# A change to a kernel

A Trainium2 kernel in raw Bass. Each change is traced through the code before it is run; then its result is given, and at the end why.

## The inputs

From the reference program:

~~~python
D_MODEL = 1024
BATCH = 1
SEQ = 1024
DEPTH = 1
HEAD_DIM = 64
BLK = 128
CONV_CH = D_MODEL // 4
CONV_K = 31
SWA_HEADS = 4
SWA_KV_HEADS = 2
SWA_WINDOW = 128
RET_HEADS = 4
RET_QK = 64
RET_V = 128
NSA_HEADS = 4
NSA_CMP_LEN = 32
NSA_CMP_STRIDE = 16
NSA_CMP_HIDDEN = 256
NSA_SLC_LEN = 64
NSA_TOPN = 8
NSA_WINDOW = 512
NSA_FORCE = 1e4
N_EXPERTS = 64
TOP_K = 6
N_GROUPS = 8
TOPK_GROUPS = 4
D_EXPERT = D_MODEL // 4
ROUTE_SCALE = 2.5
MOE_BLK = 128
N_BRANCH = 4
ALPHA = (2 * DEPTH) ** 0.25
BETA = (8 * DEPTH) ** -0.25
LN_EPS = 1e-5
NEG_INF = -1e30
IN_WIDTHS = (
    2 * CONV_CH,
    SWA_HEADS * HEAD_DIM, SWA_KV_HEADS * HEAD_DIM, SWA_KV_HEADS * HEAD_DIM,
    RET_HEADS * RET_QK, RET_HEADS * RET_QK, RET_HEADS * RET_V, RET_HEADS * RET_V,
    NSA_HEADS * HEAD_DIM,
    HEAD_DIM, HEAD_DIM, HEAD_DIM, HEAD_DIM, HEAD_DIM, HEAD_DIM,
    3 * NSA_HEADS,
    N_BRANCH * D_MODEL,
)
kernel_name = 'hybrid_conv_swa_retention_nsa_moe_deepnorm'
~~~

The reference program's inputs, by name, type and shape:

~~~text
x: float32 [1, 1024, 1024]
w_in: float32 [1, 1024, 7308]
conv_dw: float32 [1, 31, 256]
conv_db: float32 [1, 256]
conv_ln_g: float32 [1, 256]
conv_ln_b: float32 [1, 256]
swa_sink: float32 [1, 4]
ret_gn_g: float32 [1, 512]
ret_gn_b: float32 [1, 512]
nsa_pe_k: float32 [1, 32, 64]
nsa_w1_k: float32 [1, 2048, 256]
nsa_w2_k: float32 [1, 256, 64]
nsa_pe_v: float32 [1, 32, 64]
nsa_w1_v: float32 [1, 2048, 256]
nsa_w2_v: float32 [1, 256, 64]
p_conv: float32 [1, 256, 1024]
p_swa: float32 [1, 256, 1024]
p_ret: float32 [1, 512, 1024]
p_nsa: float32 [1, 256, 1024]
w_out: float32 [1, 1024, 1024]
ln1_g: float32 [1, 1024]
ln1_b: float32 [1, 1024]
router_w: float32 [1, 64, 1024]
router_b: float32 [1, 64]
moe_wg: float32 [1, 64, 1024, 256]
moe_wu: float32 [1, 64, 1024, 256]
moe_wd: float32 [1, 64, 256, 1024]
sh_wg: float32 [1, 1024, 256]
sh_wu: float32 [1, 1024, 256]
sh_wd: float32 [1, 256, 1024]
ln2_g: float32 [1, 1024]
ln2_b: float32 [1, 1024]
~~~

## The kernel

This version passes the check below. Parts that the changes do not touch are left out, as marked.

~~~python
from contextlib import ExitStack
import numpy as np
import concourse.bass as bass
from concourse import mybir
F32, F32R, I32, BF16 = mybir.dt.float32, mybir.dt.float32r, mybir.dt.int32, mybir.dt.bfloat16
ALU, ACT, AX = mybir.AluOpType, mybir.ActivationFunctionType, mybir.AxisListType
P = 128
D = 1024
S = 1024
KD = D // P
NT = S // P
HALF = 512
CONV_K, CONV_C = 31, 2
DH = 64
NCMP, CMP_LEN, CMP_STRIDE, CMP_HID = 63, 32, 16, 256
NSLC, SLC = 16, 64
E, NG, TOPG, TOPK, FE = 64, 8, 4, 6, 256
EG = E // NG
ALPHA = float(2 ** 0.25)
EPS = 1e-5
ROUTE = 2.5
BIG = 1e33
NEG = -1e30
SLOPES = [2.0 ** -(i + 1) for i in range(8)]
# ... lines 25 to 30 stand in the diff
            'sh_wg', 'sh_wu', 'sh_wd', 'ln2_g', 'ln2_b']
O_CONV, O_SQ, O_SK, O_SV, O_RQ, O_RK, O_RV, O_RG, O_NQ = 0, 512, 768, 896, 1024, 1280, 1536, 2048, 2560
O_KC, O_KS, O_VS, O_KW, O_VW, O_GT, O_MG = 2816, 2944, 3008, 3072, 3136, 3200, 3212
def constants():
    q = np.arange(P)[:, None].astype(np.float64)
    out = {}
    out['ident'] = np.eye(P)
    j = np.arange(1024)[None, :]
    d = q + 896 - j
    out['dist_sel'] = np.where(d >= 0, d, BIG)
    j = np.arange(640)[None, :]
    d = q + 512 - j
# ... lines 43 to 87 left out
def chunk_list():
# ... lines 89 to 96 left out
    gates = [('merge', (j, b), one(O_MG + b * D + j * P)) for j in range(KD) for b in range(4)]
# ... lines 98 to 249 left out
        self.eng, self.sem, self.n = eng, sem, 0
# ... lines 251 to 254 left out
def front(nc, d, c_ap, c_at, yt, gates, y_done, half_merged, wo_in, piece_in, sem, keep):
    with ExitStack() as ctx:
        work_at = (nc.sbuf_base + 31) // 32 * 32
        def sb(name, shape, dt=F32):
            return ctx.enter_context(nc.sbuf_tensor(name, shape, dt))
# ... lines 260 to 288 left out
        eps = sb('eps', [P, 1])
        bank = [ctx.enter_context(nc.psum_tensor(f'a_bank{i}', [P, HALF], F32)) for i in range(8)]
# ... lines 291 to 298 left out
        x_nat = view(reg_a, 0, NT, D)
# ... lines 300 to 386 left out
        def raw_total(c):
            return sum(16 * len(CHUNKS[k][2]) for k in range(c % 2, c + 1, 2))
# ... lines 389 to 756 left out
        def _(act):
            order = Order(act, act_order)
            def half(c, h):
                kind, i, _ = CHUNKS[c]
                act.wait_ge(half_done, 2 * c + h + 1)
                if kind == 'merge':
# ... lines 763 to 765 left out
                    order.after(act.activation(gate_out[:, m % 2, :], bank[h][:, :], ACT.Tanh, scale=0.5))
# ... lines 767 to 779 left out
                if kind == 'kskw':
                    cols = slice(h * HALF, (h + 1) * HALF)
                    act.activation(k_slc[0:64, cols], bank[h][0:64, :], ACT.Copy)
                    act.activation(k_win[64:128, cols], bank[h][64:128, :], ACT.Copy).then_inc(half_out, 1)
                    return
                f, kw = (ACT.Tanh, dict(scale=0.5)) if kind in ('conv_gate', 'gate') else (ACT.Copy, {})
                act.activation(home(c, h), bank[h][:, :], f, **kw).then_inc(half_out, 1)
            for item in SCHEDULE:
                what = item[0]
                if item == ('xt', 4):
                    act.wait_ge(w_first_in, 16 * len(CHUNKS[0][2]))
                    act.activation(w_hi[:, 0, 0:4, :], w_raw[:, 0, 0:4, :], ACT.Copy).then_inc(w_first_hi, 1)
                if item == ('xt', 8):
                    act.wait_ge(w_in_s[0], raw_total(0))
                    act.activation(w_hi[:, 0, 4:8, :], w_raw[:, 0, 4:8, :], ACT.Copy).then_inc(w_hi_ready, 1)
                if item == ('mm', 2):
                    act.wait_ge(w_in_s[1], raw_total(1))
                    act.activation(w_hi[:, 1, :, :], w_raw[:, 1, :, :], ACT.Copy).then_inc(w_hi_ready, 1)
# ... lines 798 to 802 left out
                elif what == 'xt':
# ... lines 804 to 806 left out
                    act.activation(x_hi[:, k, h * HALF:(h + 1) * HALF], bank[2 + g % 4][:, :], ACT.Copy
                                   ).then_inc(x_hi_ready, 1)
                elif what == 'conv_var':
                    act.wait_ge(eps_ready, 1)
                    act.wait_ge(conv_var_done, 1)
                    for h in range(2):
                        ins = act.activation(conv_r[:, h * HALF:(h + 1) * HALF], bank[4 + h][:, :], ACT.Sqrt,
                                             bias=eps[:, 0:1])
# ... lines 815 to 818 left out
                elif what == 'ret_a':
# ... lines 820 to 825 left out
                    act.activation(v_n[:, s, :, :], T[:, 0:2 * P], ACT.Copy)
                    act.activation(RET[pair]['g'][:, :, n * P:(n + 1) * P],
                                   T[:, 2 * P:4 * P].rearrange('p (e c) -> p e c', e=2), ACT.Copy).then_inc(ret_v_out, 1)
                elif what == 'ret_norm':
                    pair = item[1]
                    act.wait_ge(ret_v_out, NT * (pair + 1))
                    act.activation(RET[pair]['th'], RET[pair]['g'], ACT.Tanh, scale=0.5).then_inc(ret_th, 1)
                    act.wait_ge(ret_mv, pair + 1)
                    act.activation(o_rstd[:, :], o_mv[:, :, 1], ACT.Sqrt, bias=eps[:, 0:1]).then_inc(ret_sd, 1)
                elif what == 'fill':
# ... lines 836 to 843 left out
                    elif kind == 'gate':
                        act.activation(gate_n[:, :, :], B[:, 0:96].rearrange('p (n g) -> p n g', n=NT), ACT.Copy, scale=0.5,
                                       bias=0.5).then_inc(fill_out, 1)
# ... lines 847 to 858 left out
                    act.activation(out, src, ACT.Copy).then_inc(fill_out, 1)
                elif what == 'out':
# ... lines 861 to 866 left out
                    act.activation(out_t[:, n % 2], bank[7][:, 256 * (n % 2):256 * (n % 2) + 256], ACT.Copy
                                   ).then_inc(tile_out, 1)
                elif what == 'exp':
# ... lines 870 to 875 left out
                    if pr['kind'] == 'swa':
                        act.activation(e_sink[:, s:s + 1], sink8[:, h:h + 1], ACT.Exp, scale=0.125,
                                       bias=m_neg[:, s:s + 1])
                    act.activation(soft[s][:, 0:L], soft[s][:, 0:L], ACT.Exp, scale=0.125, bias=m_neg[:, s:s + 1],
                                   accum_out=den[:, s:s + 1]).then_inc(exp_done, 1)
# ... lines 881 to 885 left out
                elif what == 'hidden_t':
                    act.wait_ge(hid_t_done, 1)
                    act.activation(hid[:, :, 0:NCMP],
                                   bank[2][:, 0:256].rearrange('p (j c) -> p j c', j=4)[:, :, 0:NCMP], ACT.Copy
                                   ).then_inc(hid_out, 1)
                elif what == 'compress':
                    act.wait_ge(cmp_done, 1)
                    act.activation(k_cmp[:, 0:NCMP], bank[3][:, 0:NCMP], ACT.Copy)
                    act.activation(v_cmp[0:NCMP, :], bank[4][0:NCMP, 0:DH], ACT.Copy).then_inc(cmp_out, 1)
                elif what == 'cmp_score':
                    n = item[1]
                    act.wait_ge(cmax_done, n + 1)
                    act.activation(cs[:, n % 2, :, :], cs[:, n % 2, :, :], ACT.Exp, scale=0.125).then_inc(cexp_done, 1)
            for i in range(2):
                act.wait_ge(gate_stored[i], 16 * len(gate_index))
            def p_high(j):
# ... lines 902 to 904 left out
                act.activation(p_hi[j % 2][:, :, :], p_raw[j % 2][:, :, :], ACT.Copy).then_inc(p_hi_ready, 1)
            for i, (a, b, cols) in enumerate(PIECES):
# ... lines 907 to 911 left out
                act.activation(y_hi[i // 4][:, a:b, :], y_raw(a, b, cols), ACT.Copy).then_inc(y_hi_ready, 1)
# ... lines 913 to 915 left out
        def _(dve):
            order = Order(dve, dve_order)
            dve.memset(eps[:, :], EPS).then_inc(eps_ready, 1)
            dve.memset(state[:, :, :], 0.0).then_inc(state_zero, 1)
            order.after(dve.memset(conv_h[:, :, 0:CONV_K - 1], 0.0))
            for item in SCHEDULE:
# ... lines 922 to 995 left out
                elif what == 'ret_b':
# ... lines 997 to 1009 left out
                    for e in range(2):
                        dve.bn_stats(o_stats[:, e * NT + n, :], O[:, e * P:(e + 1) * P])
                    dve.tensor_copy(R['v'][:, :, n * P:(n + 1) * P],
                                    O[:, 0:2 * P].rearrange('p (e c) -> p e c', e=2)).then_inc(ret_state, 1)
                elif what == 'ret_norm':
# ... lines 1015 to 1017 left out
                    for j in range(16):
                        ins = dve.bn_aggr(o_mv[:, j, :], o_stats[:, j, :])
# ... lines 1020 to 1163 left out
def back(nc, d, c_at, merged, w_out, work, rings_at, half_merged, wo_in, piece_in, consts_moe, x1d, acc, acc_odd, x1, out, sem):
    with ExitStack() as ctx:
        def sb(name, shape, dt=F32):
            return ctx.enter_context(nc.sbuf_tensor(name, shape, dt))
        x1_n = x1[:, 0:NT * D].rearrange('p (n d) -> p n d', d=D)
        x1_t = x1[:, NT * D + NU * D:2 * NT * D].rearrange('p (t k c) -> p t k c', t=NU, c=P)
        spare = x1[:, 2 * NT * D:2 * NT * D + 2048]
# ... lines 1171 to 1176 left out
        x1_late = sb('x1_late', [P, NT - NU, KD, P])
        assert nc.sbuf_base == late_at + 4 * (NT - NU) * D
        turned_x1 = lambda t: x1_t[:, t, :, :] if t < NU else x1_late[:, t - NU, :, :]
        bank = [ctx.enter_context(nc.psum_tensor(f'e_bank{i}', [P, HALF], F32)) for i in range(8)]
        s_gu = sh[:, 0:4096].rearrange('p (k f) -> p k f', k=KD)
# ... lines 1182 to 1187 left out
        norm1 = sb('norm1', [P, 2 * D])
        g1, b1 = norm1[:, 0:D], norm1[:, D:2 * D]
# ... lines 1190 to 1192 left out
        r_nat, r_t = x1_n[0:E, NT - 1, :], sb('r_t', [P, KD, E])
        eps = sb('b_eps', [P, 1])
        stats, mv, sd = sb('ln_stats', [P, 2, 2, 6]), sb('ln_mv', [P, 2, 2]), sb('ln_sd', [P, 2])
        w_gu = nc.alloc_sbuf_tensor_at('w_gu', [P, 4, 2, KD, FE], F32, offset=rings_at)
        w_d = nc.alloc_sbuf_tensor_at('w_d', [P, 4, 2, D], F32, offset=rings_at + 4 * 2 * KD * S)
# ... lines 1198 to 1200 left out
        tail_gu = w_gu[:, 0, :, :, :].rearrange('p m k f -> p (m k f)').rearrange('p (k f) -> p k f', k=KD)
        tail_d = w_gu[:, 1, 0, :, :].rearrange('p k f -> p (k f)').rearrange('p (k n) -> p k n', k=2)
        d_hi, d_lo, h_hi, h_lo = (nc.alloc_sbuf_tensor_at(name, [P, 2, n], F32R, offset=sh_at + at) for name, n, at in (
            ('d_hi', D, 0), ('d_lo', D, 8 * D), ('h_hi', P, 16 * D), ('h_lo', P, 16 * D + 8 * P)))
        d_hi, d_lo, h_hi, h_lo = d_hi[:, :, :], d_lo[:, :, :], h_hi[:, :, :], h_lo[:, :, :]
        work_at, spare_at = rings_at - 4 * KD * S, rings_at + 4 * (KD * S + 2 * NT * D)
        u_hi = nc.alloc_sbuf_tensor_at('u_hi', [P, 2, 2, 2, FE], F32R, offset=work_at + 4 * 6 * D)
        x_hi = nc.alloc_sbuf_tensor_at('x_g_hi', [P, 2, KD, P], F32R, offset=work_at + 4 * 2 * D)
        x_lo = nc.alloc_sbuf_tensor_at('x_g_lo', [P, 4, P], F32R, offset=sh_at + 16 * D + 16 * P)
        u_lo = [nc.alloc_sbuf_tensor_at(f'u_lo{j}', [P, 2, 2, FE], F32R, offset=at) for j, at in enumerate(
            (sh_at + 20 * D, spare_at))]
        x_gt = work[:, 2048:4096].rearrange('p (s k c) -> p s k c', s=2, c=P)
        wo_hi = nc.alloc_sbuf_tensor_at('wo_hi', [P, 4, D], F32R, offset=rings_at + 4 * 2 * KD * S)
# ... lines 1214 to 1219 stand in the diff
        assert nc.sbuf_base == zero_at + 4 * D
        zero = nc.alloc_sbuf_tensor_at('zero', [P, D], F32, offset=zero_at)[:, :]
        mask, run, pos = (spare[:, 512 * i:512 * (i + 1)].rearrange('p (n e) -> p n e', n=NT) for i in range(3))
        small = lambda at, width: spare[:, 1536 + at:1536 + at + width]
        biased, t8, cand, cut, gate_w = small(0, E), small(64, E), small(128, E + 2), small(194, E + 2), small(260, E)
        gs, cut_g, top_g, top, g_sum = small(324, 12), small(336, 12), small(348, 8), small(356, 8), small(364, 1)
        steps = work[:, 0:512].rearrange('p (e s) -> p e s', s=8)
        info = sb('info', [P, NT, E, 6], BF16)
        table, ends = sb('table', [1, 2 * MAXB + 1], I32), sb('ends', [1, E], I32)
        words = sb('words', [1, MAXB - 4], I32)
        table_f, words_f = work[0:1, 3072:3072 + 2 * MAXB], work[0:1, 3072 + 2 * MAXB:3072 + 3 * MAXB - 4]
        found, idx_f = sb('found', [P, 2, 6]), sb('idx_f', [P, 1])
        row_gate = sb('row_gate', [P, 4])
        idx_kept, idx, idx_out = sb('idx_kept', [P, 2], I32), sb('idx', [P, 2], I32), sb('idx_out', [P, 2], I32)
# ... lines 1234 to 1239 stand in the diff
        r_tr, r_ready, c_order, eps_set = sem('r_tr'), sem('r_ready'), sem('c_order'), sem('b_eps_set')
        mix_done, xa_ready, mv_done, sd_done, pre_read, x1_done = (sem('mix_done'), sem('xa_ready'), sem('mv_done'),
                                                                   sem('sd_done'), sem('pre_read'), sem('x1_done'))
        x1_tr, x1_t_out, router_done, x1_stored = sem('x1_tr'), sem('x1_t_out'), sem('router_done'), sem('x1_stored')
        scored, tail_in = sem('scored'), sem('tail_in')
        wo_hi_ready, wo_lo_ready, m_hi_ready, m_lo_ready = (
            sem(n) for n in ('wo_hi_ready', 'wo_lo_ready', 'm_hi_ready', 'm_lo_ready'))
        d_hi_ready, d_lo_ready, h_hi_ready = sem('d_hi_ready'), sem('d_lo_ready'), sem('h_hi_ready')
        zero_set, zero_in = sem('zero_set'), sem('zero_in')
        scattered = [sem('scattered0'), sem('scattered1')]
        odd_in = [sem(f'odd_in{t}') for t in range(NT)]
# ... lines 1251 to 1255 left out
        s_silu, s_h, s_ht, s_ht_out, s_down, s_y, s_acc_ready = (
            sem(n) for n in ('s_silu', 's_h', 's_ht', 's_ht_out', 's_down', 's_y', 's_acc_ready'))
        acc_in = [sem('acc_in0'), sem('acc_in1')]
        x_scaled, acc_rest, last_done = sem('x_scaled'), sem('acc_rest'), sem('last_done')
# ... lines 1260 to 1262 left out
        oh_ready, idx_done, idx_ready, xt_done, xgt_ready, sg_ready, h_ready, ht_done, ht_ready, \
            y_act, gathers, so_ready = (
                sem(n) for n in ('oh_ready', 'idx_done', 'idx_ready', 'xt_done', 'xgt_ready', 'sg_ready',
                                 'h_ready', 'ht_done', 'ht_ready', 'y_act', 'gathers', 'so_ready'))
        scale_done, normed, gained = sem('scale_done'), sem('normed'), sem('gained')
        ln_in2, mv_done2, sd_done2, row_done, out_stored, f_order = (
            sem(n) for n in ('ln_in2', 'mv_done2', 'sd_done2', 'row_done', 'out_stored', 'f_order'))
        block = ctx.enter_context(nc.Block())
        CREDIT = ((gu_blocks, 2), (d_blocks, 2), (h_ready, 2), (ht_done, 2), (y_act, 1), (xt_done, 1),
# ... lines 1272 to 1279 left out
        def up_weights(slot, j):
            return w_gu[:, bass.ds(slot, 1), :, 4 + 2 * j:6 + 2 * j, :].rearrange('p a m k f -> p (a m) (k f)')
# ... lines 1282 to 1284 left out
        def _(sp):
            def load_up(e, s):
                for m, name in enumerate(('moe_wg', 'moe_wu')):
                    sp.dma_start(w_gu[:, s, m, :, :].rearrange('p k f -> p (k f)'),
# ... lines 1289 to 1314 left out
            sp.dma_start(x1_n[:, 0, :], d['x'][0, 0:P, :]).then_inc(x_in[0], 16)
            sp.dma_start(g1, d['ln1_g'].broadcast_to([P, D])).then_inc(ln_in, 16)
            sp.dma_start(b1, d['ln1_b'].broadcast_to([P, D])).then_inc(ln_in, 16)
            sp.dma_start(cst[:, :], consts_moe).then_inc(e_in, 16)
            sp.dma_start(rb[:, :], d['router_b'].broadcast_to([P, E])).then_inc(e_in, 16)
            for t in range(1, NT):
                if t == NT - 1:
                    sp.wait_ge(r_tr, 1)
                sp.dma_start(x1_n[:, t, :], d['x'][0, t * P:(t + 1) * P, :]).then_inc(x_in[t], 16)
            for i, name in enumerate(('sh_wg', 'sh_wu')):
                sp.dma_start(s_gu[:, :, i * FE:(i + 1) * FE], d[name][0].rearrange('(k p) f -> p k f', p=P)
                             ).then_inc(e_in, 16)
            sp.dma_start(s_d[:, :, :], d['sh_wd'][0].rearrange('(k p) n -> p k n', p=P)).then_inc(e_in, 16)
            for t in range(NT):
                if t == NT - 1:
                    sp.wait_ge(mix_done, NT)
                    load_up(0, 0)
                sp.wait_ge(x1_done, t + 1)
                sp.dma_start(x1d[t * P:(t + 1) * P, :], x1_n[:, t, :]).then_inc(x1_stored, 16)
# ... lines 1334 to 1350 stand in the diff
            step(2, 2, 0)
            step(3, 3, 0)
            with sp.Fori(1, E // 4 - 1) as i:
                for s in range(4):
                    step(4 * i + s, s, i)
            for k in range(E - 4, E):
                step(k, k % 4, k // 4)
                if k == E - 3:
                    sp.wait_ge(gu_blocks, blocks_until(E - 4) + 2)
                    for i, name in enumerate(('sh_wg', 'sh_wu')):
                        sp.dma_start(tail_gu[:, :, i * FE:(i + 1) * FE], d[name][0].rearrange('(k p) f -> p k f', p=P)
                                     ).then_inc(tail_in, 16)
                if k == E - 2:
                    sp.wait_ge(gu_blocks, blocks_until(E - 3) + 2)
                    sp.dma_start(tail_d, d['sh_wd'][0].rearrange('(k p) n -> p k n', p=P)).then_inc(tail_in, 16)
                    sp.dma_start(g2, d['ln2_g'].broadcast_to([P, D])).then_inc(ln_in2, 16)
                    sp.dma_start(b2, d['ln2_b'].broadcast_to([P, D])).then_inc(ln_in2, 16)
            sp.wait_ge(d_blocks, 2 * n + 4)
            sp.wait_ge(scattered[0], 16 * n + 32)
            for t in range(NT):
                sp.dma_start(rows2[:, t, :], acc[t * P:(t + 1) * P, :]).then_inc(acc_row_in[t], 16)
            for t in range(NT - 1):
                sp.wait_ge(row_done, t + 1)
                sp.dma_start(out[0, t * P:(t + 1) * P, :], rows2[:, t, :]).then_inc(out_stored, 16)
            for h in range(2):
                cols = slice(h * HALF, (h + 1) * HALF)
                sp.wait_ge(last_done, h + 1)
                sp.dma_start(out[0, S - P:S, cols], rows2[:, NT - 1, cols]).then_inc(out_stored, 16)
            sp.wait_ge(out_stored, 16 * (NT + 1))
        @block.gpsimd
        def _(pool):
# ... lines 1382 to 1389 left out
            def shared_hidden(t):
                s = t % 2
                pool.wait_ge(s_silu, t + 1)
                if t >= 2:
                    pool.wait_ge(s_ht, t - 1)
                pool.tensor_tensor(hidden[:, s, :], silu[:, s, :], u_sb[:, s, :], ALU.mult).then_inc(s_h, 1)
# ... lines 1396 to 1400 left out
            pool.memset(zero, 0.0).then_inc(zero_set, 1)
            pool.wait_ge(zero_set, 1)
            for t in range(2):
                merged_low(t)
            pool.wait_ge(mix_done, 1)
            pool.dma_start(x1d[S:S + P, :], zero).then_inc(zero_in, 16)
            pool.dma_start(acc[S:S + P, :], zero).then_inc(scattered[0], 16)
            pool.dma_start(acc_odd[S:S + P, :], zero).then_inc(scattered[1], 16)
            for t in range(NT):
                pool.dma_start(acc_odd[t * P:(t + 1) * P, :], zero).then_inc(zero_in, 16)
            for t in range(2, NT):
# ... lines 1412 to 1420 stand in the diff
                    for k in range(2):
                        gather(k, k)
                pool.wait_ge(s_y, t + 1)
                pool.tensor_tensor(s_acc[:, s, :], s_acc[:, s, :], s_row[:, s, :], ALU.add).then_inc(s_acc_ready, 1)
                pool.wait_ge(s_acc_ready, t + 1)
# ... lines 1426 to 1433 stand in the diff
                    gather(1 - s, b + 3)
                pool.wait_ge(y_act, b + 2)
                pool.wait_ge(so_ready, b + 2)
                pool.wait_ge(scattered[s], 16 * i + 16)
                pool.sem_inc(gathers, 1)
                pool.indirect_dma_start(out=(acc, acc_odd)[s][:, :], out_offset=bass.IndirectOffsetOnAxis(ap=idx_out[:, s:s + 1], axis=0),
                                        in_=y_out[:, s, :], in_offset=None, bounds_check=S - 1, oob_is_err=False,
                                        compute_op=ALU.add
                                        ).then_inc(scattered[s], 16)
            pool.wait_ge(zero_in, 16 * NT + 16)
            with pool.Fori(0, n) as i:
# ... lines 1445 to 1453 left out
            for t in range(NT):
                pool.wait_ge(acc_row_in[t], 48)
                pool.dma_start(out=rows2[:, t, :], in_=acc_odd[t * P:(t + 1) * P, :], accum_op=ALU.add).then_inc(odd_in[t], 16)
            pool.wait_ge(ln_in2, 32)
            for t in range(NT - 1):
                pool.wait_ge(gained, t + 1)
                pool.tensor_tensor(rows2[:, t, :], rows2[:, t, :], b2, ALU.add).then_inc(row_done, 1)
        @block.tensor
        def _(pe):
# ... lines 1463 to 1474 left out
                pe.wait_ge(m_lo_ready, t + 1)
                for h in range(2):
                    cols = slice(h * HALF, (h + 1) * HALF)
                    for k in range(4):
                        for i, (m, w) in enumerate(((m_hi[:, t % 2, k, :], wo_hi), (m_hi[:, t % 2, k, :], wo_lo),
                                                    (m_lo[:, k, rows], wo_hi))):
                            ins = pe.matmul(bank[2 * (t % 2) + h][:, :], m, w[:, k, cols], start=False,
                                            stop=k == 3 and i == 2)
                ins.then_inc(mix_done, 1)
            def shared_up(t, part=None):
                s = t % 2
# ... lines 1486 to 1492 stand in the diff
            def shared_turn(t):
                pe.wait_ge(s_h, t + 1)
                if t:
                    pe.wait_ge(s_ht_out, t)
                for j in range(2):
                    ins = pe.transpose(bank[4][:, j * P:(j + 1) * P], hidden[:, t % 2, j * P:(j + 1) * P], ident)
                ins.then_inc(s_ht, 1)
            def shared_down(t):
                if t:
                    pe.wait_ge(s_y, t)
                pe.wait_ge(s_ht_out, t + 1)
                for h in range(2):
                    for j in range(2):
                        ins = pe.matmul(bank[2 + h][:, :], hid_t[t % 2][:, j, :], s_d[:, j, h * HALF:(h + 1) * HALF],
                                        start=j == 0, stop=j == 1)
                ins.then_inc(s_down, 1)
# ... lines 1509 to 1516 left out
            def up(blk, s, e, part):
# ... lines 1518 to 1525 left out
                for k in range(4 * part, 4 * part + 4):
# ... lines 1527 to 1532 left out
                    else:
                        ins = pe.matmul(out, x_gt[:, s, k, :],
                                        w_gu[:, bass.ds(e & 3, 1), :, k, :].rearrange('p a m f -> p (a m) f'),
# ... lines 1536 to 1538 left out
            def down(b, s):
                pe.wait_ge(d_lo_ready, 2 * b + 2)
                pe.wait_ge(ht_ready, b + 2)
                pe.wait_ge(y_act, b + 1)
# ... lines 1543 to 1568 left out
            def router(t):
# ... lines 1570 to 1573 left out
                for k in range(KD):
                    ins = pe.matmul(bank[6][:, t * E:(t + 1) * E], turned_x1(t)[:, k, :], r_t[:, k, :],
                                    start=k == 0, stop=k == KD - 1)
                ins.then_inc(router_done, 1)
            def turn_x1(t):
# ... lines 1579 to 1581 left out
                for k in range(KD):
                    ins = pe.transpose(bank[4 + k // 4][:, (k % 4) * P:(k % 4 + 1) * P], x1_n[:, t, k * P:(k + 1) * P],
                                       ident1[:, :])
                ins.then_inc(x1_tr, 1)
            def blocks():
                pe.wait_ge(ek_done, 1)
                for i in range(2):
                    pe.matmul(bank[5][0:1, i * MAXB:(i + 1) * MAXB], ek[:, i:i + 1], ident, start=True, stop=True)
                pe.matmul(bank[5][0:1, 2 * MAXB:2 * MAXB + 1], ek[:, 2:3], const('ones')[:, 0:1], start=True,
                          stop=True).then_inc(tab_done, 1)
            def tail_turn(t):
                pe.wait_ge(s_h, t + 1)
                for j in range(2):
                    ins = pe.transpose(bank[6 + t % 2][:, j * P:(j + 1) * P],
                                       hidden[:, t % 2, j * P:(j + 1) * P], ident)
# ... lines 1597 to 1603 stand in the diff
                        ins = pe.matmul(bank[2 + 2 * (t % 2) + h][:, :], tail_t[:, t % 2, j, :],
                                        tail_d[:, j, h * HALF:(h + 1) * HALF], start=j == 0, stop=j == 1)
                ins.then_inc(s_down, 1)
            pe.wait_ge(half_merged, 2 * KD)
            pe.wait_ge(wo_in, 64)
            rows_out(0)
            pe.wait_ge(id_in, 32)
            for k in range(KD):
                ins = pe.transpose(bank[7][:, k * E:(k + 1) * E], r_nat[:, k * P:(k + 1) * P], ident1[0:E, 0:E])
            ins.then_inc(r_tr, 1)
            for t in range(NT - 1):
                rows_out(t + 1)
# ... lines 1616 to 1622 left out
            shared_up(0)
# ... lines 1624 to 1627 left out
            shared_up(1, 0)
            router(NT - 1)
            shared_up(1, 1)
            shared_turn(0)
            shared_up(2, 0)
            counts(NT - 2)
            counts(NT - 1)
            shared_up(2, 1)
            shared_down(0)
            blocks()
            shared_turn(1)
            shared_up(3, 0)
            n = trips(pe)
            e_first = [expert_of(pe, blk) for blk in range(3)]
            find(0, 0, e_first[0])
            find(1, 1, e_first[1])
# ... lines 1644 to 1658 stand in the diff
                    e_up, e_find = w & 63, (w >> 6) & 63
                pe.wait_ge(h_ready, b + 3)
                pe.wait_ge(ht_ready, b + 1)
                for j in range(2):
                    ins = pe.transpose(bank[6][:, j * P:(j + 1) * P],
                                       hidden[:, s, :].rearrange('p (c k) -> p k c', k=2)[:, j, :], ident)
# ... lines 1665 to 1671 stand in the diff
                    find(b + 3, 1 - s, e_find)
                if ahead1:
                    up(b + 1, 1 - s, e_up, 1)
                if ahead:
                    turn(b + 2, s, 16 * i + 32)
                down(b, s)
            turn(1, 1, 16)
            pe.wait_ge(words_ready, 1)
            with pe.Fori(0, n) as i:
                for s in range(2):
# ... lines 1682 to 1693 stand in the diff
            tail_down(6)
            tail_turn(7)
            tail_down(7)
        @block.scalar
        def _(act):
            def turned(blk, s):
                act.wait_ge(xt_done, blk + 2)
                act.wait_ge(gu_blocks, blk + 1)
                high = x_gt if isinstance(blk, int) and blk == 0 else x_hi
                act.activation(x_gt[:, s, 0:4, :], bank[4][:, :].rearrange('p (k c) -> p k c', k=4), ACT.Copy)
                act.activation(high[:, s, 4:8, :], bank[5][:, :].rearrange('p (k c) -> p k c', k=4), ACT.Copy
                               ).then_inc(xgt_ready, 1)
            def up_high(slot, j):
                act.activation(up_part(u_hi[:, j, :, :, :]), up_weights(slot, j), ACT.Copy).then_inc(u_hi_ready, 1)
# ... lines 1708 to 1711 left out
            def x1_turned(t):
                act.wait_ge(x1_tr, t + 1)
                for h in range(2):
                    ins = act.activation(turned_x1(t)[:, 4 * h:4 * h + 4, :],
                                         bank[4 + h][:, :].rearrange('p (k c) -> p k c', k=4), ACT.Copy)
# ... lines 1717 to 1720 left out
            def shared_gated(t):
                s = t % 2
                act.wait_ge(s_gu_done, t + 1)
                if t >= 2:
                    act.wait_ge(s_h, t - 1)
                act.activation(silu[:, s, :], bank[s][:, 0:FE], ACT.Silu)
                act.activation(u_sb[:, s, :], bank[s][:, FE:2 * FE], ACT.Copy).then_inc(s_silu, 1)
            def merged_high(t):
                if t >= 2:
                    act.wait_ge(mix_done, t - 1)
                act.activation(m_hi[:, t % 2, :, :], merged[:, 4:8, t * P:(t + 1) * P], ACT.Copy).then_inc(m_hi_ready, 1)
# ... lines 1732 to 1734 left out
            for k in range(4):
                act.activation(wo_hi[:, k, :], w_out[:, 4 + k, :], ACT.Copy).then_inc(wo_hi_ready, 1)
            merged_high(1)
            act.wait_ge(r_tr, 1)
            act.activation(r_t[:, :, :], bank[7][:, :].rearrange('p (k e) -> p k e', e=E), ACT.Copy).then_inc(r_ready, 1)
            act.wait_ge(eps_set, 1)
            for t in range(NT):
                act.wait_ge(x_in[t], 32)
                act.activation(x1_n[:, t, :], x1_n[:, t, :], ACT.Copy, scale=ALPHA).then_inc(xa_ready, 1)
                if t:
                    x1_turned(t - 1)
                if 2 <= t < NT - 1:
                    scored_rows(t - 2)
                act.wait_ge(mv_done, t + 1)
                act.activation(sd[:, t % 2:t % 2 + 1], mv[:, t % 2, 1:2], ACT.Sqrt, bias=eps[:, 0:1]).then_inc(sd_done, 1)
                if t + 2 < NT:
                    merged_high(t + 2)
            scored_rows(NT - 3)
            scored_rows(NT - 2)
            x1_turned(NT - 1)
            scored_rows(NT - 1)
# ... lines 1756 to 1771 stand in the diff
                act.wait_ge(s_down, t + 1)
                for h in range(2):
                    ins = act.activation(s_acc[:, s, h * HALF:(h + 1) * HALF], bank[2 + h][:, :], ACT.Copy)
                ins.then_inc(s_y, 1)
# ... lines 1776 to 1782 stand in the diff
            gated(0, 0)
            def tail_gated(t):
                act.wait_ge(s_gu_done, t + 1)
                act.activation(silu[:, t % 2, :], bank[t % 2][:, 0:FE], ACT.Silu).then_inc(s_silu, 1)
            def tail_turned(t):
                act.wait_ge(s_ht, t + 1)
                act.activation(tail_t[:, t % 2, :, :], bank[6 + t % 2][:, 0:2 * P].rearrange(
                    'p (j c) -> p j c', j=2), ACT.Copy).then_inc(s_ht_out, 1)
            def down_high(b, e):
                act.wait_ge(d_landed, e + 1)
                act.wait_ge(d_blocks, b + 2)
                for j in range(2):
                    act.activation(d_hi[:, j, :], w_d[:, bass.ds(e & 3, 1), j, :].rearrange('p a f -> p (a f)'), ACT.Copy
                                   ).then_inc(d_hi_ready, 1)
            def body(b, s, i, ahead1=True, ahead=True):
                w = word_of(act, b)
                down_high(b, w & 63)
                act.wait_ge(ht_done, b + 3)
                act.activation(h_hi, bank[6][:, 0:2 * P].rearrange('p (j c) -> p j c', j=2), ACT.Copy
                               ).then_inc(h_hi_ready, 1)
# ... lines 1803 to 1809 stand in the diff
                    turned(b + 2, s)
                    up_high((w >> 6) & 3, 1)
                act.wait_ge(d_blocks, b + 3)
                act.wait_ge(scattered[s], 16 * i + 16)
                act.activation(y_out[:, s, 0:HALF], bank[2][:, :], ACT.Copy)
                act.activation(y_out[:, s, HALF:D], bank[3][:, :], ACT.Copy).then_inc(y_act, 1)
            act.wait_ge(words_ready, 1)
            turned(1, 1)
            with act.Fori(0, n) as i:
                for s in range(2):
# ... lines 1820 to 1853 stand in the diff
            order = Order(dve, d_order)
            X = order.after
            dve.memset(eps[:, :], EPS).then_inc(eps_set, 1)
            dve.memset(cand[:, E:E + 2], 1e30)
            dve.memset(gs[:, NG:12], 1e30)
            def normed1(t):
                s, row = t % 2, x1_n[:, t, :]
                dve.wait_ge(mix_done, t + 1)
                dve.wait_ge(xa_ready, t + 1)
                for h in range(2):
                    cols = slice(h * HALF, (h + 1) * HALF)
                    ins = dve.scalar_tensor_tensor(row[:, cols], bank[2 * s + h][:, :], 0.5, row[:, cols], ALU.mult, ALU.add)
                ins.then_inc(pre_read, 1)
                dve.wait_ge(pre_read, t + 1)
                for h in range(2):
                    ins = dve.bn_stats(stats[:, s, h, :], row[:, h * HALF:(h + 1) * HALF])
                X(ins)
                dve.bn_aggr(mv[:, s, :], stats[:, s, :, :]).then_inc(mv_done, 1)
                dve.wait_ge(sd_done, t + 1)
                X(dve.reciprocal(sd[:, s:s + 1], sd[:, s:s + 1]))
                X(dve.tensor_scalar(row, row, mv[:, s, 0:1], sd[:, s:s + 1], ALU.subtract, ALU.mult))
# ... lines 1875 to 1983 left out
            def hide(blk, s):
                dve.wait_ge(sg_ready, blk + 1)
                dve.wait_ge(ht_done, blk + 1)
# ... lines 1987 to 2036 left out
            rows(2, 0)
            up_low(1, expert_of(dve, 1) & 3)
            hide(0, 0)
            one_hots(3, 1)
            row_low(1, 1)
            dve.wait_ge(words_ready, 1)
            with dve.Fori(0, n) as i:
                for s in range(2):
                    body(2 * i + s, s, i)
            def tail_hidden(t):
                dve.wait_ge(s_silu, t + 1)
                dve.tensor_tensor(hidden[:, t % 2, :], bank[t % 2][:, FE:2 * FE], silu[:, t % 2, :], ALU.mult
# ... lines 2049 to 2060 stand in the diff
                dve.wait_ge(sd_done2, t + 1)
                X(dve.reciprocal(sd[:, s:s + 1], sd[:, s:s + 1]))
                dve.scalar_tensor_tensor(shift[:, t:t + 1], mv[:, s, 0:1], -1.0, sd[:, s:s + 1], ALU.mult, ALU.mult)
                dve.tensor_copy(scale[:, t:t + 1], sd[:, s:s + 1]).then_inc(scale_done, 1)
            def gain(t):
                dve.wait_ge(normed, t + 1)
# ... lines 2067 to 2089 stand in the diff
            gain(NT - 2)
            dve.wait_ge(normed, NT)
            for h in range(2):
                cols = slice(h * HALF, (h + 1) * HALF)
                X(dve.tensor_tensor(rows2[:, NT - 1, cols], rows2[:, NT - 1, cols], g2[:, cols], ALU.mult))
                dve.tensor_tensor(rows2[:, NT - 1, cols], rows2[:, NT - 1, cols], b2[:, cols], ALU.add).then_inc(last_done, 1)
def program(nc, d, consts, c_at, consts_moe, e_at, out):
    yt = nc.dram_tensor('yt', (10, P, S), F32, kind='Internal').ap()
    gates = nc.dram_tensor('gates', (KD, 4, P, S), F32, kind='Internal').ap()
    x1d = nc.dram_tensor('x1d', (S + P, D), F32, kind='Internal').ap()
    acc, acc_odd = (nc.dram_tensor(k, (S + P, D), F32, kind='Internal').ap() for k in ('acc', 'acc_odd'))
    with ExitStack() as ctx:
        def sem(name):
            return ctx.enter_context(nc.semaphore(name))
# ... lines 2104 to 2115 left out
        x1 = ctx.enter_context(nc.sbuf_tensor('x1', [P, 2 * KD * S + 2048], F32))
# ... lines 2117 to 2119 left out
def kernel(**inputs):
# ... lines 2121 to 2127 left out
    out = nc.dram_tensor('out_0', (1, S, D), F32, kind='ExternalOutput').ap()
# ... lines 2129 to 2131 left out
~~~

## The check

Each version is built for the chip and then run in the instruction-level simulator with its race detector on. The run must end, and the outputs must be finite and agree with the reference within bounds. A version can fail by a data race, a semaphore race, a deadlock, NaN or inf, wrong values, a read of memory that it has not written, or a refusal by the build. The simulator fills memory that was never written with NaN and refuses most reads of bytes that still belong to an earlier tile. The race detector takes semaphore waits and drains, with what follows from them, as order. Queue order serves between TensorE's matmuls and transposes, except in the row-tile case below; on another engine it does not order a compute instruction's write after an earlier compute instruction's read, whatever the distance. It also counts as data races, when nothing orders them, two engines on one PSUM bank and 32-partition quadrant, reads included; two matmuls from different row tiles of one tiling mode into one bank and quadrant; and two Pool instructions in which different Q7 cores both read or both write the same 16 partitions, the cores being counted from each operand's start partition. A wait on an engine's compute instruction covers its earlier compute instructions. Most reads of SBUF or PSUM bytes last written under another tensor's name are refused, padding included.

## Change 1, to the kernel above

~~~diff
--- before.py
+++ after.py
@@ -25,6 +25,8 @@
 SLOPE_SWA, SLOPE_NSA = SLOPES[:4], SLOPES[4:]
 MAXB = 128
 NU = NT // 2
+NM = NU + 1
+BY_ACT = (0, 2, 4)
 IN_NAMES = ['x', 'w_in', 'conv_dw', 'conv_db', 'conv_ln_g', 'conv_ln_b', 'swa_sink', 'ret_gn_g', 'ret_gn_b',
             'nsa_pe_k', 'nsa_w1_k', 'nsa_w2_k', 'nsa_pe_v', 'nsa_w1_v', 'nsa_w2_v', 'p_conv', 'p_swa', 'p_ret',
             'p_nsa', 'w_out', 'ln1_g', 'ln1_b', 'router_w', 'router_b', 'moe_wg', 'moe_wu', 'moe_wd',
@@ -1214,6 +1216,7 @@
         wo_lo = nc.alloc_sbuf_tensor_at('wo_lo', [P, 4, D], F32R, offset=rings_at + 4 * 4 * D)
         m_hi = nc.alloc_sbuf_tensor_at('m_hi', [P, 2, 4, P], F32R, offset=late_at + 4 * (NT - NU - 1) * D)
         m_lo = nc.alloc_sbuf_tensor_at('m_lo', [P, 4, S], F32R, offset=work_at + 4 * 4 * S)
+        squares = w_gu[:, 2, 0, 0:4, :].rearrange('p k f -> p (k f)')
         g2, b2 = (w_gu[:, 1, 1, 4 * i:4 * i + 4, :].rearrange('p k f -> p (k f)') for i in range(2))
         zero_at = (nc.sbuf_base + 31) // 32 * 32
         one_hot = sb('one_hot', [P, 2, NT, P], BF16)
@@ -1234,6 +1237,8 @@
         rows2 = x1[:, NT * D:2 * NT * D].rearrange('p (n d) -> p n d', d=D)
         tail_t = u_sb.rearrange('p s (j c) -> p s j c', j=2)
         scale, shift = sb('ln2_scale', [P, NT]), sb('ln2_shift', [P, NT])
+        sums = sb('ln2_sums', [P, NT, 2])
+        row_sum, row_mean, squared = sem('row_sum'), sem('row_mean'), sem('squared')
         e_in, s_gu_done = sem('early_in'), sem('s_gu_done')
         x_in = acc_row_in = piece_in
         ln_in, id_in = sem('ln_in'), sem('id_in')
@@ -1334,17 +1339,17 @@
             load_up(1, 1)
             load_down(0, 0)
             load_down(1, 1)
-            for t in range(NU, NT):
-                sp.wait_ge(x_scaled, t - NU + 1)
+            for t in range(NM, NT):
+                sp.wait_ge(x_scaled, t - NM + 1)
                 sp.dma_start(acc[t * P:(t + 1) * P, :], x1_n[:, t, :]).then_inc(acc_rest, 16)
             up_landed(0, 0)
             up_landed(1, 0)
             down_landed(0, 0)
-            sp.wait_ge(s_y, NU)
+            sp.wait_ge(s_y, NM)
             load_up(2, 2)
             load_down(2, 2)
             load_down(3, 3)
-            sp.wait_ge(acc_rest, 16 * (NT - NU))
+            sp.wait_ge(acc_rest, 16 * (NT - NM))
             load_up(3, 3)
             n = trips(sp)
             step(1, 1, 0)
@@ -1412,9 +1417,9 @@
                 merged_low(t)
             pool.wait_ge(mix_done, NT)
             shared_hidden(0)
-            for t in range(NU):
+            for t in range(NM):
                 s = t % 2
-                if t + 1 < NU:
+                if t + 1 < NM:
                     shared_hidden(t + 1)
                 if t == 1:
                     pool.wait_ge(x1_stored, 16 * NT)
@@ -1426,8 +1431,8 @@
                 pool.dma_start(acc[t * P:(t + 1) * P, :], s_acc[:, s, :]).then_inc(acc_in[s], 16)
             gather(0, 2)
             for s in range(2):
-                pool.wait_ge(acc_in[s], 16 * NU // 2)
-            pool.wait_ge(acc_rest, 16 * (NT - NU))
+                pool.wait_ge(acc_in[s], 16 * ((NM + 1 - s) // 2))
+            pool.wait_ge(acc_rest, 16 * (NT - NM))
             n = trips(pool)
             def body(b, s, i, ahead=True):
                 if ahead:
@@ -1486,7 +1491,7 @@
                 if t >= 2 and part != 1:
                     pe.wait_ge(s_silu, t - 1)
                 for k in range(KD) if part is None else range(4 * part, 4 * part + 4):
-                    ins = pe.matmul(bank[s][:, :], turned_x1(t)[:, k, :], (s_gu if t < NU else tail_gu)[:, k, :], start=k == 0,
+                    ins = pe.matmul(bank[s][:, :], turned_x1(t)[:, k, :], (s_gu if t < NM else tail_gu)[:, k, :], start=k == 0,
                                     stop=k == KD - 1)
                 if part != 0:
                     ins.then_inc(s_gu_done, 1)
@@ -1597,7 +1602,7 @@
                 ins.then_inc(s_ht, 1)
             def tail_down(t):
                 pe.wait_ge(s_ht_out, t + 1)
-                if t >= NU + 2:
+                if t >= NM + 2:
                     pe.wait_ge(s_y, t - 1)
                 for h in range(2):
                     for j in range(2):
@@ -1644,15 +1649,18 @@
             shared_up(3, 1)
             shared_down(1)
             shared_turn(2)
+            shared_up(4)
             shared_down(2)
             shared_turn(3)
             shared_down(3)
-            pe.wait_ge(s_ht_out, NU)
+            shared_turn(4)
+            shared_down(4)
+            pe.wait_ge(s_ht_out, NM)
             turn(0, 0, 16)
             find(2, 0, e_first[2])
             for part in range(2):
                 up(0, 0, e_first[0], part)
-            pe.wait_ge(s_y, NU)
+            pe.wait_ge(s_y, NM)
             def body(b, s, i, ahead1=True, ahead=True):
                 if ahead1:
                     w = word_of(pe, b + 1)
@@ -1665,7 +1673,7 @@
                 ins.then_inc(ht_done, 1)
                 if not ahead1:
                     pe.wait_ge(tail_in, 48)
-                    shared_up(NU)
+                    shared_up(NM)
                 if ahead1:
                     up(b + 1, 1 - s, e_up, 0)
                 if ahead:
@@ -1682,12 +1690,9 @@
                     body(2 * i + s, s, i)
             body(2 * n, 0, n, ahead=False)
             body(2 * n + 1, 1, n, ahead1=False, ahead=False)
-            shared_up(5)
-            tail_turn(4)
-            pe.wait_ge(y_act, 2 * n + 3)
-            tail_down(4)
             shared_up(6)
             tail_turn(5)
+            pe.wait_ge(y_act, 2 * n + 3)
             tail_down(5)
             shared_up(7)
             tail_turn(6)
@@ -1756,16 +1761,17 @@
             act.wait_ge(x1_done, NT)
             shared_gated(0)
             act.wait_ge(x1_stored, 16 * NT)
-            for t in range(NU):
+            for t in range(NM):
                 s = t % 2
                 act.wait_ge(s_ht, t + 1)
                 if t >= 2:
                     act.wait_ge(s_down, t - 1)
                 act.activation(hid_t[t % 2], bank[4][:, 0:2 * P].rearrange('p (j c) -> p j c', j=2), ACT.Copy
                                ).then_inc(s_ht_out, 1)
-                if t + 1 < NU:
+                if t + 1 < NM:
                     shared_gated(t + 1)
-                act.activation(x1_n[:, NU + t, :], x1_n[:, NU + t, :], ACT.Copy, scale=ALPHA).then_inc(x_scaled, 1)
+                if t < NT - NM:
+                    act.activation(x1_n[:, NM + t, :], x1_n[:, NM + t, :], ACT.Copy, scale=ALPHA).then_inc(x_scaled, 1)
                 if t >= 2:
                     act.wait_ge(acc_in[s], 16 * (t // 2))
                 act.activation(s_row[:, s, :], x1_n[:, t, :], ACT.Copy, scale=ALPHA)
@@ -1776,7 +1782,7 @@
             turned(0, 0)
             n = trips(act)
             e_one = expert_of(act, 1)
-            act.wait_ge(s_acc_ready, NU)
+            act.wait_ge(s_acc_ready, NM)
             act.wait_ge(gu_landed, e_one + 1)
             for j in range(2):
                 up_high(e_one & 3, j)
@@ -1803,7 +1809,7 @@
                 if ahead1:
                     gated(b + 1, 1 - s)
                 else:
-                    tail_gated(NU)
+                    tail_gated(NM)
                 if ahead:
                     act.wait_ge(gu_landed, ((w >> 6) & 63) + 1)
                     up_high((w >> 6) & 3, 0)
@@ -1820,34 +1826,46 @@
                     body(2 * i + s, s, i)
             body(2 * n, 0, n, ahead=False)
             body(2 * n + 1, 1, n, ahead1=False, ahead=False)
+            def row_sums(t):
+                act.wait_ge(odd_in[t], 16)
+                act.activation(rows2[:, t, :], rows2[:, t, :], ACT.Copy, accum_out=sums[:, t, 0:1]).then_inc(row_sum, 1)
+                act.wait_ge(row_mean, BY_ACT.index(t) + 1)
+                act.activation(squares, rows2[:, t, :], ACT.Square, scale=-1.0, bias=mv[:, t % 2, 0:1],
+                               accum_out=sums[:, t, 1:2]).then_inc(squared, 1)
             def deviation(t):
-                act.wait_ge(mv_done2, t + 1)
-                act.activation(sd[:, t % 2:t % 2 + 1], mv[:, t % 2, 1:2], ACT.Sqrt, bias=eps[:, 0:1]).then_inc(sd_done2, 1)
+                if t in BY_ACT:
+                    act.wait_ge(squared, BY_ACT.index(t) + 1)
+                    act.activation(sd[:, t % 2:t % 2 + 1], sums[:, t, 1:2], ACT.Sqrt, scale=1.0 / D, bias=eps[:, 0:1]
+                                   ).then_inc(sd_done2, 1)
+                else:
+                    act.wait_ge(mv_done2, sum(i not in BY_ACT for i in range(t + 1)))
+                    act.activation(sd[:, t % 2:t % 2 + 1], mv[:, t % 2, 1:2], ACT.Sqrt, bias=eps[:, 0:1]).then_inc(sd_done2, 1)
             def normal(t):
                 act.wait_ge(scale_done, t + 1)
                 act.activation(rows2[:, t, :], rows2[:, t, :], ACT.Identity, scale=scale[:, t:t + 1],
                                bias=shift[:, t:t + 1]).then_inc(normed, 1)
-            tail_gated(5)
-            tail_turned(4)
-            act.wait_ge(s_h, NU + 1)
             tail_gated(6)
             tail_turned(5)
+            act.wait_ge(s_h, NM + 1)
+            tail_gated(7)
+            tail_turned(6)
+            row_sums(0)
             deviation(0)
             deviation(1)
             normal(0)
+            act.wait_ge(s_down, NM + 1)
+            tail_turned(7)
+            normal(1)
+            row_sums(2)
             deviation(2)
-            normal(1)
             deviation(3)
             normal(2)
-            act.wait_ge(s_h, NU + 2)
-            tail_gated(7)
-            act.wait_ge(s_down, NU + 1)
-            tail_turned(6)
-            act.wait_ge(s_down, NU + 2)
-            tail_turned(7)
+            normal(3)
+            row_sums(4)
             for t in range(4, NT):
                 deviation(t)
-                normal(t - 1)
+                if t > 4:
+                    normal(t - 1)
             normal(NT - 1)
         @block.vector
         def _(dve):
@@ -2049,12 +2067,11 @@
                                   ).then_inc(s_h, 1)
             body(2 * n, 0, n, ahead=False)
             body(2 * n + 1, 1, n, ahead1=False, ahead=False)
-            dve.wait_ge(ht_done, 2 * n + 3)
-            tail_hidden(4)
             dve.wait_ge(ht_done, 2 * n + 4)
             tail_hidden(5)
-            dve.wait_ge(s_ht, NU + 1)
             tail_hidden(6)
+            dve.wait_ge(s_ht, NM + 1)
+            tail_hidden(7)
             dve.wait_ge(ln_in2, 32)
             def scales(t):
                 s = t % 2
@@ -2067,23 +2084,27 @@
                 dve.tensor_tensor(rows2[:, t, :], rows2[:, t, :], g2, ALU.mult).then_inc(gained, 1)
             for t in range(NT):
                 s = t % 2
-                if t == 5:
-                    dve.wait_ge(s_ht, NU + 2)
-                    tail_hidden(7)
-                dve.wait_ge(odd_in[t], 16)
-                if t >= NU:
+                if t not in BY_ACT:
+                    dve.wait_ge(odd_in[t], 16)
+                if t >= NM:
                     dve.wait_ge(s_down, t + 1)
                     for h in range(2):
                         cols = slice(h * HALF, (h + 1) * HALF)
                         ins = dve.tensor_tensor(rows2[:, t, cols], rows2[:, t, cols], bank[2 + 2 * s + h][:, :], ALU.add)
                     ins.then_inc(s_y, 1)
                     dve.wait_ge(s_y, t + 1)
-                for h in range(2):
-                    ins = dve.bn_stats(stats[:, s, h, :], rows2[:, t, h * HALF:(h + 1) * HALF])
-                X(ins)
-                dve.bn_aggr(mv[:, s, :], stats[:, s, :, :]).then_inc(mv_done2, 1)
-                if t:
-                    scales(t - 1)
+                if t in BY_ACT:
+                    if t:
+                        scales(t - 1)
+                    dve.wait_ge(row_sum, BY_ACT.index(t) + 1)
+                    dve.tensor_scalar(mv[:, s, 0:1], sums[:, t, 0:1], 1.0 / D, None, ALU.mult).then_inc(row_mean, 1)
+                else:
+                    for h in range(2):
+                        ins = dve.bn_stats(stats[:, s, h, :], rows2[:, t, h * HALF:(h + 1) * HALF])
+                    X(ins)
+                    dve.bn_aggr(mv[:, s, :], stats[:, s, :, :]).then_inc(mv_done2, 1)
+                    if t:
+                        scales(t - 1)
                 if t >= 2:
                     gain(t - 2)
             scales(NT - 1)
~~~

### Trace

1. Hunks in order.
 - Constants: `NM = 5`, `BY_ACT = (0, 2, 4)`.
 - `squares`: 1024 columns of `w_gu` slot 2, m 0.
 - `sums` [P,8,2]; semaphores `row_sum`, `row_mean`, `squared`.
 - SP: `acc_rest` rows become 5..7; `s_y` wait becomes 5.
 - Pool: early shared tiles become 0..4; `acc_in` targets change.
 - PE: `shared_up` weight choice, `tail_down` bound, tile 4 moved ahead of the expert loop, tail now 5..7.
 - ACT: five early tiles, three scaled rows, `row_sums`, new tail order.
 - DVE: tail hiddens 5..7; LN2 means of rows 0, 2, 4 come from ACT sums.

2. Early pipeline, tile 4. `shared_up(4)` writes bank 0 after `s_silu` >= 3; both ACT reads of tile 2's bank precede that increment. ACT at t=3 runs `shared_gated(4)` (`s_gu_done` >= 5). Pool at t=3 runs `shared_hidden(4)` (`s_silu` 5, `s_ht` >= 3), giving `s_h` 5. `shared_turn(4)` needs `s_h` 5 and `s_ht_out` 4. ACT t=4 needs `s_ht` 5 and `s_down` >= 3. `shared_down(4)` needs `s_y` 4 and `s_ht_out` 5. ACT reaches `s_y` 4 without needing anything from `shared_turn(4)`. No cycle.

3. Does the final `acc_in` wait fit? `16 * ((NM + 1 - s) // 2)` gives 48 for s=0 (tiles 0, 2, 4) and 32 for s=1 (tiles 1, 3). At t=4 ACT waits `acc_in[0]` >= 32, met by tiles 0 and 2. Exact.

4. Aliasing of x1. `spare_at` is `rings_at + 4*(KD*S + 2*NT*D)` and `spare` begins at x1 element 16384. If those two are the same place, x1 begins at `rings_at` plus 8192 elements, so `w_gu` slot 2 is `x1_n` rows 0..3 and slot 3 is rows 4..7. Does `load_up(2,2)` or `load_up(3,3)` overwrite a row still needed? Row 4 is now read by `act.activation(s_row[:, s, :], x1_n[:, t, :]`, before `s_y` reaches 5. SP waits `s_y` 5 before `load_up(2,2)`, and also `acc_rest` 48 for rows 5..7 before slot 3. `if t < NT - NM` gives exactly three scalings, rows 5, 6, 7, so `x_scaled` reaches the 3 that SP waits for. Closed.

5. Handover to the expert loop. `up(0, 0, ...)` writes bank 0, now last used by tile 4 instead of tile 2. PE has waited `s_ht_out` 5; in ACT order `shared_gated(4)` lies before that increment, and a wait covers earlier instructions. `down` writes banks 2 and 3 after `pe.wait_ge(s_y, NM)`. ACT waits `s_acc_ready` 5 before `up_high` and `gated(0, 0)`, so the Pool reads of `silu[:,0]` and `u_sb[:,0]` and the PE read of `hidden[:,0]` by tile 4 are over. `hide(0, 0)` waits `sg_ready` 1, behind that same ACT wait. The DVE lines around `up_low` are left out, so their waits cannot be quoted.

6. Last body: `shared_up(5)` now writes bank 1 where tile 4 wrote bank 0. Bank 1 holds block 2n+1 itself, with s=1. Is it free? PE first waits `h_ready` >= b+3; with credit 2 that is `hide(b)` complete, which itself waited `sg_ready` b+1. Both ACT and DVE reads of the bank are over. `tail_gated(5)` writes `silu[:,1]`, read by `hide(2n+1)`; ACT's `ht_done` >= b+3 is the transpose after that hide. Closed.

7. Tail on PE.
 - `shared_up(6)`: bank 0, `s_silu` >= 5.
 - `tail_turn(5)`: bank 7, `s_h` >= 6, behind the whole DVE body.
 - `tail_down(5)`: banks 4, 5 after `y_act` 2n+3 (credit 1 plus 2n+2 blocks), so ACT's `turned` reads are over too.
 - `shared_up(7)`: bank 1 after `tail_turn(5)`, hence after `tail_hidden(5)`.
 - `tail_turn(6)`: bank 6, `s_h` 7, behind ACT's and DVE's last reads of it.
 - `tail_down(6)`: banks 2, 3.
 - `tail_turn(7)`: bank 7, `s_h` 8, which implies `tail_gated(7)`, after ACT's `tail_turned(5)`.
 - `tail_down(7)`: t >= NM+2 = 7, waits `s_y` 6, DVE's add of tile 5 from banks 4, 5.

8. Tail buffers. `tail_hidden(5)` and `(6)` follow `ht_done` 2n+4, covering both `hidden` halves. `tail_hidden(7)` waits `s_ht` 6, `tail_turn(5)`. `tail_gated(7)` waits `s_h` 6 for `silu[:,1]`. `tail_turned(7)` rewrites `tail_t[:,1]` after `s_down` 6, `tail_down(5)`. All counts agree.

9. ACT/DVE handshake by hand.
 - ACT `row_sums(0)`: `odd_in[0]`, `row_sum` 1. DVE t=0: `row_mean` 1. ACT: `squared` 1, `deviation(0)`, `sd_done2` 1.
 - DVE t=1: `bn_aggr` gives `mv_done2` 1, then `scales(0)`. ACT `deviation(1)` needs 1; `normal(0)` follows.
 - DVE t=2 runs `scales(1)` before waiting `row_sum` 2; ACT runs `normal(1)` before `row_sums(2)`. This order avoids a cycle. ACT's intervening `tail_turned(7)` needs `s_ht` 8, which depends on `s_h` 8 and not on LN2.
 - t=3: `mv_done2` 2, `scales(2)` after `deviation(2)`; then `deviation(3)`, `normal(2)`.
 - t=4: `scales(3)`, `normal(3)`, `row_sums(4)`, `row_mean` 3.
 - t=5: `mv_done2` 3, matching rows 1, 3, 5; `scales(4)`, `gain(3)` with `normed` 4. Rows 6 and 7 need 4 and 5. PE's `s_y` 6 wait is met at t=5.

10. Is the write of `mv[:,0,0:1]` at t=2 ordered after DVE's own read in `scales(0)`? Queue order would not serve. In `scales(1)` the `X(dve.reciprocal(...))` waits on a later DVE instruction, which covers it. ACT's Square read of that mean precedes `squared`, then `sd_done2` 1, which `scales(0)` awaited. At t=6 the `X(ins)` after `bn_stats` plays the same part. `sd[:,0]` is rewritten by `deviation(2)` after `normal(1)` saw `scale_done` 2. Closed.

11. `squares` bytes. It is never read, so stale names do not matter. Who else uses slot 2? Expert 62's weights. ACT's write follows `odd_in[0]`, behind SP's `d_blocks` 2n+4, so every up and down product is over. The lines of `step` that await the slot's load are left out; SP's queue reaches the `acc` loads only after step 63. Successive writes of `squares` are separated by ACT's own `squared` waits.

12. Operands and arithmetic. The Trainium skill's page on ScalarE gives `func(scale * in + bias)`, with per-partition bias and an accumulator output. Square of (mean - x), summed, times 1/D plus EPS under Sqrt is the deviation. The in-place Copy preserves `rows2`; Square's read of it waits `row_mean`, which follows `row_sum`. `sums[:, t, 0:1]` and `[..., 1:2]` are written before each read. `mv[:, s, 1]` is not used for rows 0, 2, 4. Row 4's `acc` now carries ALPHA*x1 plus the shared output, so DVE adds nothing until t >= 5.

13. Growth is 64 bytes and three semaphores; neither total can be formed from the printed lines. The riskiest new access is PE's `shared_up(5)` into bank 1, closed by `h_ready` >= b+3. Next is `squares`, closed by `odd_in[0]`. No fault was found; what remains is unseen waits on DVE and in `step`. The forecast is a pass.

Verdict before the run: it passes the check (chance of passing: 84 in 100).

### Result

The version passed the check. It also gave the right result on a Trainium2 chip.

## Why change 1 passed

A near version failed with a semaphore race:

~~~text
SemaphoreRace: DVE (I-13607) increments semaphore 215:mv_done2 from 1 to 2 and is not ordered after Activation (I-12392)'s wait for it >= 1, which can be met by Activation (I-12390) (incremented it to 1) and also by this update: on hardware the wait may pass after either.
~~~

From that version to this one:

~~~diff
--- before.py
+++ after.py
@@ -1239,5 +1239,5 @@
         scale, shift = sb('ln2_scale', [P, NT]), sb('ln2_shift', [P, NT])
         sums = sb('ln2_sums', [P, NT, 2])
-        row_sum, row_mean = sem('row_sum'), sem('row_mean')
+        row_sum, row_mean, squared = sem('row_sum'), sem('row_mean'), sem('squared')
         e_in, s_gu_done = sem('early_in'), sem('s_gu_done')
         x_in = acc_row_in = piece_in
@@ -1832,11 +1832,12 @@
                 act.wait_ge(row_mean, BY_ACT.index(t) + 1)
                 act.activation(squares, rows2[:, t, :], ACT.Square, scale=-1.0, bias=mv[:, t % 2, 0:1],
-                               accum_out=sums[:, t, 1:2]).then_inc(mv_done2, 1)
+                               accum_out=sums[:, t, 1:2]).then_inc(squared, 1)
             def deviation(t):
-                act.wait_ge(mv_done2, t + 1)
                 if t in BY_ACT:
+                    act.wait_ge(squared, BY_ACT.index(t) + 1)
                     act.activation(sd[:, t % 2:t % 2 + 1], sums[:, t, 1:2], ACT.Sqrt, scale=1.0 / D, bias=eps[:, 0:1]
                                    ).then_inc(sd_done2, 1)
                 else:
+                    act.wait_ge(mv_done2, sum(i not in BY_ACT for i in range(t + 1)))
                     act.activation(sd[:, t % 2:t % 2 + 1], mv[:, t % 2, 1:2], ACT.Sqrt, bias=eps[:, 0:1]).then_inc(sd_done2, 1)
             def normal(t):
@@ -2094,4 +2095,6 @@
                     dve.wait_ge(s_y, t + 1)
                 if t in BY_ACT:
+                    if t:
+                        scales(t - 1)
                     dve.wait_ge(row_sum, BY_ACT.index(t) + 1)
                     dve.tensor_scalar(mv[:, s, 0:1], sums[:, t, 0:1], 1.0 / D, None, ALU.mult).then_inc(row_mean, 1)
@@ -2101,6 +2104,6 @@
                     X(ins)
                     dve.bn_aggr(mv[:, s, :], stats[:, s, :, :]).then_inc(mv_done2, 1)
-                if t:
-                    scales(t - 1)
+                    if t:
+                        scales(t - 1)
                 if t >= 2:
                     gain(t - 2)
~~~

The easiest place to break was the LN2 handshake, where rows 0, 2 and 4 finish their variance on ACT and the other rows on DVE. Here each semaphore has one incrementing engine: ACT's Square raises `squared`, and only DVE's `bn_aggr` raises `mv_done2`. `deviation` waits the matching count, `BY_ACT.index(t) + 1` or `sum(i not in BY_ACT for i in range(t + 1))`.

The near version ended the Square with `.then_inc(mv_done2, 1)` and waited `act.wait_ge(mv_done2, t + 1)`. ACT I-12390 raised it to 1. DVE then reached row 1's `bn_aggr`, likely I-13607, before the `scales(0)` that waits on ACT's `sd_done2`. Nothing ordered that increment after ACT's wait for 1, I-12392, or after I-12390, so either increment could meet it. The deciding rule is the message's: where one engine's increment meets a wait, a second engine's increment that can also meet it must be ordered after that wait or after the increments that the wait counted.

The moved `scales(t - 1)` prevents a second fault, which the near version also carried and its message does not report. With it after `dve.wait_ge(row_sum, ...)`, DVE at row 2 would wait for `row_sum` 2 while ACT's `normal(1)`, queued before `row_sums(2)`, waited for `scale_done` 2 from `scales(1)`.

The trace in hindsight. Step 9 decided it: `row_sum`, `row_mean`, `squared` and `mv_done2` recount as written, with `mv_done2` at 1, 2, 3 for rows 1, 3, 5, and `scales(1)` placed before the wait for `row_sum` 2. It named that order as what avoids a cycle, but did not ask whether two engines raise one semaphore with no order between the increments, which is the fault the near run shows. Step 5 left the DVE waits around `up_low` open, and step 11 rested partly on the left-out lines of `step`; the pass reports no fault at either in the simulator. The run on a chip also gave the right result.

To carry over. When a change moves part of a statistic to another engine, give each engine its own completion semaphore and recount every wait. Then check that no engine waits for the new producer before issuing what that producer's earlier queue entries need.
